# A change to a kernel

A Trainium2 kernel in raw Bass. Each change is traced through the code before it is run; then its result is given, and at the end why.

## The inputs

From the reference program:

~~~python
D_MODEL = 1024
BATCH = 1
SEQ = 512
DEPTH = 2
N_MIXERS = 2
N_A = (DEPTH + 1) // 2
N_B = DEPTH // 2
EPS = 1e-6
M_HEADS = 8
M_DV = D_MODEL // M_HEADS
M_DK = M_DV // 2
M_CHUNK = 128
GATE_CAP = 15.0
A_IN = 2 * M_HEADS * M_DK + 2 * D_MODEL + 2 * M_HEADS
G_CHUNK = 128
G_FFN = 4 * D_MODEL
G_HALF = G_FFN // 2
G_GROUP = 128
G_GROUPS = G_HALF // G_GROUP
FFN_HIDDEN = 4 * D_MODEL
DEPTH_2 = 1
Q_BLOCK = 128
H_A = 8
QK_NOPE = 128
QK_ROPE = 64
V_DIM = 128
Q_LORA = 256
KV_LORA = 128
ROPE_THETA = 10000.0
H_B = 16
KV_B = 4
GROUP = H_B // KV_B
HD_B = 64
WINDOW = 128
NUM_BUCKETS = 32
MAX_DISTANCE = 128
D_FF = 2816
CONV_W = 3
W_IN_SIZES = (Q_LORA, KV_LORA + QK_ROPE, H_B * HD_B, KV_B * HD_B, KV_B * HD_B, D_MODEL, D_MODEL)
W_IN_COLS = sum(W_IN_SIZES)
W_IN_SPLITS = tuple(int(s) for s in np.cumsum(W_IN_SIZES)[:-1])
_drawn_inputs = setup_inputs
def setup_inputs(seed=0):
    out = dict(first_inputs(seed))
    for name, value in second_inputs(seed + 1).items():
        if name != "x":
            out[name + "_2"] = value
    return out
def setup_inputs(seed=0):
    import zlib
    import numpy as np
    out = dict(_drawn_inputs(seed))
    spreads = {}
    factors = {'b_b_in': 7.853,
     'b_ln_g': 3.307,
     'b_ln_b': 8.0,
     'norm1_g_2': 5.248,
     'q_a_norm_g_2': 8.0,
     'kv_a_norm_g_2': 8.0,
     'sinks_2': 8.0,
     'conv_b_2': 19.99,
     'norm2_g_2': 7.882}
    for name, (base, spread) in spreads.items():
        noise = np.random.default_rng([zlib.crc32(name.encode()), seed]).standard_normal(out[name].shape)
        drawn = base * np.exp(spread * noise) if base else spread * noise
        out[name] = __import__('jax').numpy.asarray(drawn.astype(out[name].dtype))
    for name, factor in factors.items():
        out[name] = (out[name] * factor).astype(out[name].dtype)
    return out
~~~

## The kernel

This version passes the check below. Parts that the changes do not touch are left out, as marked.

~~~python
import math
from contextlib import ExitStack
import numpy as np
import concourse.bass as bass
from concourse import mybir
F32 = mybir.dt.float32
F32R = mybir.dt.float32r
I32 = mybir.dt.int32
ALU = mybir.AluOpType
ACT = mybir.ActivationFunctionType
AX = mybir.AxisListType.X
P = 128
S = 512
D = 1024
KB = D // P
NC = S // P
EPS = 1e-6
HID = 4 * D
HEADS = 8
# ... lines 20 to 23 left out
QL, KVL, ROPE = 256, 128, 64
WH, WKV, WD, SPAN = 16, 4, 64, 384
W_IN2 = QL + KVL + ROPE + WH * WD + 2 * WKV * WD + 2 * D
DFF = 2816
FB = DFF // P
TILE = 2048
# ... lines 30 to 34 left out
COL, at = {}, 0
for rows in ROWS:
    for name, n in rows:
        COL.setdefault(name, at)
# ... lines 39 to 45 stand in the diff
for name, tiles, blocks in PHASES:
    T0[name], N0[name] = t, n
    t, n = t + tiles, n + tiles * blocks
TOTAL_Q = n // 4
NORMS = [("x0", 8), ("q_lat", 2), ("kv_lat", 1), ("fin", 1)]
NI = {name: i for i, (name, _) in enumerate(NORMS)}
SQ0 = {name: sum(k for _, k in NORMS[:i]) for i, (name, _) in enumerate(NORMS)}
BOUNDS = {"a_out": 0, "ffn0": 1, "b_out": 2, "ffn1": 3, "out2": 4}
G0 = {"ffn0": 0, "ffn1": HID // P}
GHI0 = {"ffn0": 4, "ffn1": HID // P + 8}
PAIRS = {name: 4 * i for i, name in enumerate(["a_out last", "ffn0 first", "ffn0 last", "b_out last", "ffn1 first",
                                               "ffn1 last", "in2 first", "out2 last"])}
NEXT = {"a_out": "ffn0", "ffn0": "b_in", "b_out": "ffn1", "ffn1": "in2", "out2": "conv"}
HALF = S // 2
ADA_HEAD = 8
# ... lines 61 to 66 stand in the diff
PI_IN = float(np.nextafter(np.float32(math.pi), np.float32(0)))
def program(nc, A, out):
    ctx = ExitStack()
    with ctx:
# ... lines 71 to 75 left out
        region.at = base
# ... lines 77 to 80 left out
        def at(name, reg, shape, dt=F32, off=0):
            return nc.alloc_sbuf_tensor_at(name, shape, dt, offset=place[reg] + off)
# ... lines 83 to 90 left out
        def sem(name):
            if name not in sems:
                sems[name] = ctx.enter_context(nc.semaphore(name))
            return sems[name]
        X = at("x_res", "X", [P, KB, S])
        h_hi = at("h_hi", "H", [P, KB, S], F32R)
        h_lo = at("h_lo", "H", [P, KB, S], F32R, 16384)
        g_hi = at("g_hi", "G", [P, KB, S], F32R)
        g_lo = at("g_lo", "G", [P, KB, S], F32R, 16384)
        Y = at("y_acc", "Y", [P, KB, S])
        raw = [at(f"raw{i}", "RAW", [P, TILE], F32, i * 8192) for i in range(2)]
        w_hi = [at(f"w_hi{i}", "WHI", [P, TILE], F32R, i * 8192) for i in range(2)]
        w_lo = [at(f"w_lo{i}", "WLO", [P, TILE], F32R, i * 8192) for i in range(2)]
        ada_raw = at("ada_raw", "AD", [P, KB, 256])
        T = [at(f"tmp{i}", "T", [P, S], F32, i * 2048) for i in range(4)]
# ... lines 106 to 117 left out
        V = sm("vcols", [P, NCOL])
# ... lines 119 to 127 left out
        bank = [ctx.enter_context(nc.psum_tensor(f"bank{i}", [P, S], F32)) for i in range(8)]
# ... lines 129 to 182 left out
        qb = at("qb", "G", [P, KB, S])
        kb = at("kb", "G", [P, 2, S], F32, 16384)
        vb = at("vb", "G", [P, NC, 256], F32, 20480)
        qlat = at("qlat", "G", [P, 2, S], F32, 24576)
        ckv = at("ckv", "G", [P, 1, S], F32, 28672)
        krope = at("krope", "G", [P, 1, S], F32, 30720)
        qlat_lo = at("qlat_lo", "G", [P, 2, S], F32R, 24576)
        ckv_lo = at("ckv_lo", "G", [P, 1, S], F32R, 28672)
        qlat_hi = at("qlat_hi", "T", [P, 2, S], F32R)
# ... lines 192 to 200 stand in the diff
        sin = at("sin", "C", [P, S], F32, 2048)
        rt = [at(f"rope_tmp{i}", "S2", [P, S], F32, i * 2048) for i in range(2)]
        pos_i = at("pos_i", "Y", [P, S], I32)
# ... lines 204 to 208 left out
        w_bias = [at(f"w_bias{i}", "AD", [P, SPAN], F32, i * 2048) for i in range(2)]
        pt = rt + [at(f"probs_t{i}", "C", [P, S], F32, i * 2048) for i in range(2)]
        wa_p = at("wa_p", "Y", [P, 8, S])
# ... lines 212 to 214 left out
        def by_part(ap):
            x = ap[:, 0:1536].rearrange("p (k h d) -> p k h d", k=2, h=4)
            return x[:, :, :, 0:P], x[:, :, :, P:P + ROPE]
        def parts(ap):
            x = ap[:, 0:1536].rearrange("p (k n) -> p k n", k=2)
            return (x[:, :, 0:4 * P].rearrange("p k (h d) -> p k h d", h=4),
                    x[:, :, 4 * P:768].rearrange("p k (h d) -> p k h d", h=4))
        def r3(slot, kc=KB):
            return raw[slot][:, 0:kc * 256].rearrange("p (k n) -> p k n", k=kc)
        def cols(w, c0, n):
            return w.rearrange("(k p) n -> p k n", p=P)[:, :, bass.ds(c0, n)]
# ... lines 226 to 228 left out
        def f32(ap):
            return ap.bitcast(F32)
        @block.sync
        def _(sp):
            sp.dma_start(cst[:], A["cst"]).then_inc(sem("cst_in"), 16)
# ... lines 234 to 245 left out
            for a in range(ADA_HEAD):
                sp.dma_start(ada_head[a][:], cols(A["ada_w"][0], a * 256, 256)).then_inc(sem(f"ada_head{a // 2}"), 16)
            def tile_in(slot, dst, src, t):
                if t is not None:
                    sp.wait_ge(sem("split_done"), t - 1)
                sp.dma_start(dst, src).then_inc(sem(f"tile_in{slot}"), 16)
# ... lines 252 to 259 left out
            for i in range(2):
                sp.dma_start(gw_raw[:, :, 32 * i:32 * i + 8], cols(w, A_IN - 16 + 8 * i, 8)).then_inc(sem("gates_in"), 16)
# ... lines 262 to 264 left out
            def n_tiles(w, t0, n, c0=0):
                def body(i):
                    for s in range(2):
                        tile_in(s, r3(s), cols(w, (2 * i + s) * 256 + c0, 256), t0 + 2 * i + s)
                loop(sp, n // 2, body)
# ... lines 270 to 280 left out
            sp.dma_start(relb[:], A["rel_bias_2"]).then_inc(sem("t5_in"), 16)
            sp.dma_start(onehot[:], A["onehot"]).then_inc(sem("t5_in"), 16)
            sp.dma_start(bandm[:], A["bandm"]).then_inc(sem("t5_in"), 16)
# ... lines 284 to 286 left out
            sp.dma_start(bin_bc[:], row_bc(A["b_b_in"][:, 2 * D:4 * D])).then_inc(sem("bin_in"), 16)
# ... lines 288 to 291 left out
            sp.dma_start(lng_bc[:], row_bc(A["b_ln_g"])).then_inc(sem("sgu_in"), 16)
            sp.dma_start(lnb_bc[:], row_bc(A["b_ln_b"])).then_inc(sem("sgu_in"), 16)
            sp.dma_start(ws_raw[:], A["b_ws"][0].rearrange("g t s -> t g s")).then_inc(sem("sgu_in"), 16)
            n_tiles(A["b_w_in"][0], T0["b_in"] + 8, 8)
            sp.wait_ge(sem("ln_scaled"), NC)
            sp.dma_start(bs_bc[:].rearrange("p g t -> p (g t)"), row_bc(A["b_bs"])).then_inc(sem("bs_in"), 16)
            w2 = A["b_w_out"][0].rearrange("(g r) n -> r g n", r=D)
            for g in range(2):
                for j in range(4):
                    tile_in(j % 2, r3(j % 2), cols(w2[:, g, :], j * 256, 256), T0["b_out"] + 4 * g + j)
            ffn(1, T0["ffn1"])
            w, t0 = A["w_in_2"][0], T0["in2"]
            tile_in(0, r3(0), cols(w, 0, 256), t0)
            tile_in(1, r3(1)[:, :, 0:192], cols(w, QL, 192), t0 + 1)
            for half in range(2):
# ... lines 307 to 332 stand in the diff
                def ups(i, b0=b0, t0=t0):
                    for s in range(2):
                        tile_in(s, r3(s), cols(A["w_up_2"][0], 256 * i + b0 * P + s * DFF, 256), t0 + 2 * i + s)
                loop(sp, nb // 2, ups)
                t0 += nb
                for j in range(4):
                    src = down[:, b0:b0 + nb, j * 256:j * 256 + 256]
# ... lines 340 to 347 left out
        def _(pe):
            def evacuated(bk, q):
                pe.wait_ge(sem(f"evac{bk}"), q + 1)
            def tile(t, s, q, hi, lo, kc=KB, tok=False, ready=None):
                pe.wait_ge(sem("split_done"), t + 1)
                wh = w_hi[s][:, 0:kc * 256].rearrange("p (k n) -> p k n", k=kc)
                wl = w_lo[s][:, 0:kc * 256].rearrange("p (k n) -> p k n", k=kc)
                for b in range(2):
                    evacuated(2 * s + b, q)
                    for half in range(2 if tok else 1):
                        for k in range(kc):
                            if b == 0 and half == 0:
                                for which, n in ready or []:
                                    pe.wait_ge(which, n + k + 1)
                            if tok:
                                c = 2 * b + half
                                ab = [(hi[:, k, c * P:c * P + P], wh[:, k]), (hi[:, k, c * P:c * P + P], wl[:, k]),
                                      (lo[:, k, c * P:c * P + P], wh[:, k])]
                                o = bank[2 * s + b][:, half * 256:half * 256 + 256]
                            else:
                                bs = slice(b * P, b * P + P)
                                ab = [(wh[:, k, bs], hi[:, k]), (wh[:, k, bs], lo[:, k]), (wl[:, k, bs], hi[:, k])]
                                o = bank[2 * s + b][:]
                            for j, (x, y) in enumerate(ab):
                                mm = pe.matmul(o, x, y, start=(k == 0 and j == 0), stop=(k == kc - 1 and j == 2))
                    mm.then_inc(sem("block_done"), 1)
# ... lines 374 to 421 left out
            def pair(t, q, hi, lo, ready=None, between=None, within=None):
                for half in range(2):
                    hs = slice(half * HALF, half * HALF + HALF)
                    for m in range(4):
                        s, b = m // 2, m % 2
                        if half == 0:
                            pe.wait_ge(sem("split_done"), t + s + 1)
                            evacuated(m, q)
                        wh, wl = (w[s][:, 0:KB * 256].rearrange("p (k n) -> p k n", k=KB) for w in (w_hi, w_lo))
# ... lines 431 to 440 left out
                        mm.then_inc(sem("block_done" if half else "half_done"), 1)
# ... lines 442 to 602 left out
            for i in range(6):
                for s in range(2):
                    tile(2 * i + s, s, i, h_hi, h_lo, tok=i in (2, 3), ready=[(sem("h_ready"), 0)] if i == s == 0 else None)
# ... lines 606 to 614 left out
            pe.matmul(bank[6][0:WH, :], relb[:], onehot[:], start=True, stop=True).then_inc(sem("t5_mm"), 1)
# ... lines 616 to 641 left out
            for half in range(2):
                for s in range(2):
                    m = 2 * s + half
                    if half == 0:
                        pe.wait_ge(sem("split_done"), t0 + s + 1)
                    evacuated(m, q0)
                    wh, wl = (w[s][:].rearrange("p (k n) -> p k n", k=KB) for w in (w_hi, w_lo))
# ... lines 649 to 661 left out
                    mm.then_inc(sem("block_done"), 1)
# ... lines 663 to 684 left out
            t0, q0 = T0["b_out"], N0["b_out"] // 4
            for i in range(6):
                first = i < 4
                tile(t0 + i, i % 2, q0 + i // 2, h_hi if first else g_hi, h_lo if first else g_lo,
                     ready=[(sem("sgu_split"), 0 if first else 8)] if i in (0, 4) else None)
            boundary("b_out", t0 + 6, q0 + 3, g_hi, g_lo)
# ... lines 691 to 712 stand in the diff
                pe.wait_ge(sem("split_done"), t + 1)
                pe.wait_ge(sem("lat_split"), ready)
                for triples, kc in jobs:
                    evacuated(n % 4, n // 4)
                    for k in range(kc):
                        for j, (x, y) in enumerate(triples(k)):
                            mm = pe.matmul(bank[n % 4][:], x, y, start=(k == 0 and j == 0),
                                           stop=(k == kc - 1 and j == 2))
                    mm.then_inc(sem("block_done"), 1)
                    n += 1
            for i in range(2):
                wh, wl = (w[i][:, 0:1536].rearrange("p (k n) -> p k n", k=2) for w in (w_hi, w_lo))
# ... lines 725 to 727 left out
            for i in range(2):
                wh, wl = (w[i][:, 0:1024].rearrange("p (h d) -> p h d", h=4) for w in (w_hi, w_lo))
# ... lines 730 to 760 left out
            def la_pv(u):
                h, c = u // NC, u % NC
                pe.wait_ge(sem("att_pt"), u + 1)
                if c == 0 and h >= 2:
                    pe.wait_ge(sem("la_o"), h - 1)
# ... lines 766 to 769 left out
            units = HEADS * NC
            for u in range(units + LA_LAG + 2):
                if u < units:
# ... lines 773 to 775 left out
                if LA_LAG <= u < units + LA_LAG:
                    turn(0, u - LA_LAG, T[(u - LA_LAG) % 4], NC)
            def wa_span(c):
# ... lines 779 to 792 stand in the diff
                pe.wait_ge(sem("att_pt"), WA0 + u + 1)
                if c == 0 and h >= 4 and h % 2 == 0:
                    pe.wait_ge(sem("wa_o"), h // 2 - 1)
                r0 = 64 * (h % 2)
                kv, ks = h // 4, wa_span(c)
                for i, k in enumerate(ks):
# ... lines 799 to 804 stand in the diff
            for u in range(units + WA_LAG + 2):
                if u < units:
# ... lines 807 to 815 stand in the diff
            boundary("out2", t0 + 2, q0 + 1, h_hi, h_lo)
            def result_turn(b):
                o = bank[4 + b % 4 if b < 7 else 4]
# ... lines 819 to 825 left out
            for b0, nb in CONV:
                def ups(i, t0=t0, q0=q0, b0=b0):
                    for s in range(2):
                        tile(t0 + 2 * i + s, s, q0 + i, h_hi, h_lo, ready=h_halves("out2") if s == 0 and b0 == 0 else None)
                loop(pe, nb // 2, ups)
                t0, q0 = t0 + nb, q0 + nb // 2
                for j in range(4):
# ... lines 833 to 835 left out
                    tile(t0 + j, j % 2, q0 + j // 2, g_hi, g_lo, kc=nb, ready=[(sem("conv_g"), b0 + 2)] if j == 0 else None)
# ... lines 837 to 843 left out
        def _(act):
            def done(s, b, q):
                act.wait_ge(sem("block_done"), 4 * q + 2 * s + b + 1)
            def w_split(u, s, n):
                act.wait_ge(sem(f"tile_in{s}"), 16 * (u + 2))
                act.wait_ge(sem("block_done"), n)
                act.activation(w_hi[s][:], raw[s][:], ACT.Copy).then_inc(sem("hi_done"), 1)
            def step_end(u, s, q):
                w_split(u, s, 4 * q + 2 * s + 2)
            def ada_in(a, layer, piece):
                act.wait_ge(sem("ada_summed"), a)
                act.dma_start(ada_raw[:], cols(A["ada_w"][layer], piece * 256, 256)).then_inc(sem("ada_in"), 16)
# ... lines 856 to 868 left out
            def boundary(name, u, q, y, shift):
# ... lines 870 to 872 left out
                def rs_out(half, n):
                    act.wait_ge(sem(f"rs_ready{half}"), n + 1)
                    act.activation(rs_sb[:, hs[half]], bank[4 * half][:, 0:HALF], ACT.Copy).then_inc(sem(f"rs_out{half}"), 1)
# ... lines 876 to 921 left out
            for b in range(KB):
                act.wait_ge(sem("x_turned"), b + 1)
                act.activation(X[:, b], bank[b % 4][:], ACT.Copy).then_inc(sem("x_copied"), 1)
# ... lines 925 to 930 left out
            for s in range(2):
                act.wait_ge(sem(f"tile_in{s}"), 16)
                act.activation(w_hi[s][:], raw[s][:], ACT.Copy).then_inc(sem("hi_done"), 1)
            ada_in(ADA_HEAD, 0, ADA_HEAD)
            h_split(0)
            def a_in(i, kind, i0):
                for s in range(2):
                    q = i + i0
                    for b in range(2):
# ... lines 940 to 952 left out
                        x.then_inc(sem(f"evac{2 * s + b}"), 1)
# ... lines 954 to 956 left out
            def gate_step(t):
                if t == 0:
                    act.wait_ge(sem("gates_in"), 64)
                    act.activation(gw_hi[:], gw_raw[:], ACT.Copy).then_inc(sem("gw_hi"), 1)
                if 4 <= t < 8:
                    act.wait_ge(sem("k_turned"), t - 3)
                    act.activation(k_tok[:, t - 4], bank[6][:], ACT.Copy).then_inc(sem("k_tok"), 1)
# ... lines 964 to 988 left out
            for c in range(-1, NC):
# ... lines 990 to 995 left out
                for hg in range(2 if c >= 0 else 0):
                    act.wait_ge(sem("m_gated"), 2 * c + hg + 1)
                    act.activation(h_hi[:, hg:8:2, c * P:c * P + P],
                                   T[2 + hg][:].rearrange("p (h t) -> p h t", h=4), ACT.Copy).then_inc(sem("m_hi"), 1)
# ... lines 1000 to 1008 left out
            act.dma_start(t5_dram, bandm[:].unsqueeze(1).broadcast_to([WH, P, 512])).then_inc(sem("t5_out"), 16)
            def ffn(name, ada, shift):
                u0, q0 = T0[name] // 2, N0[name] // 4
                def hidden(m, j, ready, hs=slice(0, S), out_of=None, evac=True):
# ... lines 1013 to 1015 left out
                    if evac:
                        r.then_inc(sem(f"evac{m}"), 1)
# ... lines 1018 to 1020 left out
                    act.activation(g_hi[:, 2 * j + m % 2, hs], t, ACT.Copy).then_inc(sem("ffn_ghi"), 1)
                def group(g, ada=ada, last=False, first=False):
                    if first:
                        for half in range(2):
                            for m in range(4):
                                ready = ((sem("block_done"), 4 * q0 + m + 1) if half
# ... lines 1027 to 1030 left out
                    for j in range(2 if first else 0, 6 if last else 8):
# ... lines 1032 to 1034 left out
                        if j < 4:
                            for b in range(2):
                                act.wait_ge(sem("ffn_g"), G0[name] + 8 * g + 2 * j + b + 1)
                                hidden(2 * s + b, j, (sem("block_done"), 4 * q + 2 * s + b + 1))
# ... lines 1039 to 1048 left out
            def v_gelu(i, s, b):
                m = 2 * s + b
                act.wait_ge(sem(f"evac{m}"), q0 + i + 2)
# ... lines 1052 to 1063 left out
            def b_in_u(i):
                for s in range(2):
                    for b in range(2):
                        m = 2 * s + b
                        done(s, b, q0 + 4 + i)
                        act.activation(u_T[:, bass.ds(4 * i + m, 1), :].rearrange("p a n -> p (a n)"), bank[m][:],
                                       ACT.Gelu, bias=V[:, bass.ds(COL["b_b_in"] + 4 * i + m, 1)])\
                           .then_inc(sem(f"evac{m}"), 1)
                    step_end(u0 + 4 + i, s, q0 + 4 + i)
            loop(act, 4, b_in_u)
            for g in range(NSGU):
# ... lines 1075 to 1077 left out
                act.activation((h_hi if g < 8 else g_hi)[:, g % 8], u_T[:, g], ACT.Copy).then_inc(sem("sgu_hi"), 1)
# ... lines 1079 to 1086 left out
            for i in range(4):
                for s in range(2 if i else 0):
                    for b in range(2):
                        done(s, b, q0 + i)
                        m = 2 * s + b
                        src, scale = bank[m][:], 1.0
                        if i < 3:
                            dst, scale = qb[:, 4 * (i - 1) + m], WD ** -0.5
                        elif s == 0:
                            dst = kb[:, m]
# ... lines 1097 to 1103 stand in the diff
                        for m in range(4):
                            if half:
                                done(m // 2, m % 2, q0)
                            else:
                                act.wait_ge(sem("half_done"), PAIRS["in2 first"] + m + 1)
                            rows = slice(0, 64 if m == 3 else P)
                            dst = [qlat[:, 0], qlat[:, 1], ckv[:, 0], krope[0:64, 0]][m]
                            x = act.activation(dst[:, hs], bank[4 * half + m][rows, hs], ACT.Copy)
                            if half:
                                x.then_inc(sem(f"evac{m}"), 1)
                            if half and m % 2:
                                step_end(u0, m // 2, q0)
# ... lines 1116 to 1144 stand in the diff
            n, u0 = N0["low"], T0["low"] // 2
            for t, blocks in enumerate(LOW):
                for j in range(blocks):
                    act.wait_ge(sem("block_done"), n + 1)
                    if t < 2:
                        dst = qn[:, 4 * t + j] if j < 4 else qr[:, 2 * t + j - 4]
# ... lines 1151 to 1154 left out
                    act.activation(dst, bank[n % 4][:], ACT.Copy).then_inc(sem(f"evac{n % 4}"), 1)
                    n += 1
                w_split(u0 + t // 2, t % 2, n)
            scale = (P + ROPE) ** -0.5
            def turned_out(base, v, n):
# ... lines 1160 to 1162 left out
                act.activation(pt[v % 4][:, 0:n], bank[2 + v % 2][:, 0:n], ACT.Copy).then_inc(sem("att_pt"), 1)
            units = HEADS * NC
            for u in range(units + LA_LAG):
                if u < units:
# ... lines 1167 to 1169 left out
                    act.activation(T[u % 4][:], bank[4 + u % 4][:], ACT.Exp, bias=soft[:, 0, u % 8:u % 8 + 1], scale=scale,
                                   accum_out=soft[:, 1, u % 8:u % 8 + 1]).then_inc(sem("la_exp"), 1)
                if u >= LA_LAG:
                    turned_out(0, u - LA_LAG, S)
            units = WH * NC
            act.wait_ge(sem("la_o"), HEADS)
            for u in range(4, units + WA_LAG):
                h, c = u // NC - 1, u % NC
                if u >= WA_LAG:
                    turned_out(WA0, u - WA_LAG, 256 if (u - WA_LAG) % NC in (0, NC - 1) else SPAN)
                if h < WH and c == 0:
                    act.wait_ge(sem("wa_max"), h + 1)
                    i0 = 4 * (h % 2)
                    for k in range(NC):
                        n, i = 256 if k in (0, NC - 1) else SPAN, i0 + k
                        act.activation(wa_p[:, i, 0:n], wa_p[:, i, 0:n], ACT.Exp, bias=soft[:, 0, i:i + 1],
# ... lines 1186 to 1194 stand in the diff
                step_end(u0, i, q0)
            boundary("out2", u0 + 1, q0 + 1, [X[:, b] for b in range(4, KB)], None)
            def result_copy(b):
                act.wait_ge(sem("res_turned"), b + 1)
                act.activation(x_out[:, :, b * P:b * P + P],
                               bank[4 + b % 4 if b < 7 else 4][:].rearrange("p (c n) -> p c n", c=NC), ACT.Copy)\
                   .then_inc(sem("out_copied"), 1)
            u0, q0 = T0["conv"] // 2, N0["conv"] // 4
            for gi, (b0, nb) in enumerate(CONV):
                def ups(i, u0=u0, q0=q0, b0=b0):
                    for s in range(2):
                        for b in range(2):
                            m = 2 * s + b
                            done(s, b, q0 + i)
                            act.wait_ge(sem("conv_g"), 2 * i + b0 + b + 1)
                            j = s * FB + b0 + 2 * i + b
                            act.activation(T[m][:], bank[m][:], ACT.Identity,
                                           bias=V[:, bass.ds(COL["conv_b_2"] + j, 1)],
                                           scale=V[:, bass.ds(COL["conv_w_2"] + 2 * FB + j, 1)]).then_inc(sem("conv_mid"), 1)
                        if s == 0:
                            for b in range(2):
                                act.wait_ge(sem(f"evac{b}"), q0 + i + 2)
                                act.activation(T[b][:], T[b][:], ACT.Silu).then_inc(sem("conv_silu"), 1)
                        else:
                            for b in range(2):
                                act.wait_ge(sem("conv_prod"), b0 + 2 * i + b + 1)
                                act.activation(g_hi[:, bass.ds(2 * i + b, 1), :].rearrange("p a n -> p (a n)"),
                                               T[2 + b][:], ACT.Copy).then_inc(sem("conv_hi"), 1)
# ... lines 1223 to 1238 left out
            for c in (1, 3):
                act.activation(x_out[:, c], x_out[:, c], ACT.Copy, scale=rstd[:, c:c + 1]).then_inc(sem("out_normed1"), 1)
        @block.vector
        def _(dve):
            def done(s, b, q):
                dve.wait_ge(sem("block_done"), 4 * q + 2 * s + b + 1)
            def w_rest(u, s):
                dve.wait_ge(sem("hi_done"), 2 * u + s + 3)
                dve.tensor_tensor(w_lo[s][:], raw[s][:], f32(w_hi[s][:]), ALU.subtract).then_inc(sem("split_done"), 1)
# ... lines 1248 to 1271 left out
            def make_h(gain, shift):
                dve.wait_ge(sem("rs_ready"), 1)
                def rest(b):
                    dve.wait_ge(sem("hi_ready"), b + 1)
                    dve.scalar_tensor_tensor(h_lo[:, b], T[b % 4][:], mods[:, shift + b:shift + b + 1], f32(h_hi[:, b]),
                                             ALU.add, ALU.subtract).then_inc(sem("h_ready"), 1)
# ... lines 1278 to 1283 left out
            def boundary(name, q, y, add, y_gain_, gain, shift):
# ... lines 1285 to 1287 left out
                def y_out(half, m):
                    if half:
                        done(m // 2, m % 2, q)
                    else:
                        dve.wait_ge(sem("half_done"), PAIRS[name + " last"] + m + 1)
# ... lines 1293 to 1297 left out
                    if half == 0:
                        i.then_inc(sem(f"evac{m}"), 1)
# ... lines 1300 to 1387 left out
                dve.wait_ge(sem("split_done"), T0[NEXT[name]] + 2)
# ... lines 1389 to 1394 left out
            def y_block(s, b, q, y, add, squared=False, first=False, last=False):
                done(s, b, q)
                m = 2 * s + b
                if add:
                    dve.tensor_tensor(y, y, bank[m][:], ALU.add).then_inc(sem(f"evac{m}"), 1)
                else:
                    dve.tensor_copy(y, bank[m][:]).then_inc(sem(f"evac{m}"), 1)
# ... lines 1402 to 1412 left out
            for b in range(4):
                dve.sem_inc(sem(f"evac{b}"), 1)
            dve.sem_inc(sem("ffn_g"), 4)
            dve.sem_inc(sem("conv_g"), 2)
# ... lines 1417 to 1439 left out
            dve.wait_ge(sem("split_done"), 2)
            def a_in(i, i0=0, gate=False):
                for s in range(2):
# ... lines 1443 to 1446 left out
                    if gate:
                        for b in range(2):
                            m = 2 * s + b
                            dve.wait_ge(sem(f"evac{m}"), i + i0 + 2)
# ... lines 1451 to 1546 left out
            for c in range(NC):
# ... lines 1548 to 1596 left out
                for hg in range(2):
                    dve.wait_ge(sem("m_hi"), 2 * c + hg + 1)
                    dve.tensor_tensor(h_lo[:, hg:8:2, cs], v4(T[2 + hg]), f32(h_hi[:, hg:8:2, cs]),
                                      ALU.subtract).then_inc(sem("mix_out"), 1)
# ... lines 1601 to 1610 left out
            dve.tensor_tensor(bandm[:], bank[6][0:WH, :], bandm[:], ALU.add).then_inc(sem("t5_row"), 1)
# ... lines 1612 to 1667 left out
            def v_biased(i, m):
                bias = bin_bc[:, bass.ds((2 * i + m // 2) * 256, 256)].unsqueeze(1).broadcast_to([P, 2, 256])
                dve.tensor_tensor(T[m][:].rearrange("p (c n) -> p c n", c=2),
                                  bank[m][:].rearrange("p (c n) -> p c n", c=2), bias, ALU.add)\
                   .then_inc(sem(f"evac{m}"), 1)
            dve.drain()
            for b in range(2):
                for s in range(2):
                    dve.wait_ge(sem("block_done"), 4 * q0 + 2 * b + s + 1)
# ... lines 1677 to 1717 left out
            def sgu_rest(g):
                dve.wait_ge(sem("sgu_hi"), g + 1)
                dve.tensor_tensor((h_lo if g < 8 else g_lo)[:, g % 8], u_T[:, g], f32((h_hi if g < 8 else g_hi)[:, g % 8]),
                                  ALU.subtract).then_inc(sem("sgu_split"), 1)
# ... lines 1722 to 1734 left out
            for i in range(6):
# ... lines 1736 to 1739 left out
                w_rest(u0 + i // 2, s)
            boundary("b_out", q0 + 3, [Y[:, b] for b in range(4, KB)], True, ycol[:, 2], hcol[:, 3], 48 + 24)
            ffn("ffn1", False, ycol[:, 3], col("norm1_g_2", 0, 8), None)
# ... lines 1743 to 1751 stand in the diff
            dve.drain()
            dve.tensor_copy(ang_k[:], ang_i[:])
            dve.drain()
# ... lines 1755 to 1758 left out
                src = ang_r
            dve.tensor_scalar(ang_r[:], ang_r[:], PI_IN, -PI_IN, ALU.min, ALU.max)
            dve.drain()
# ... lines 1762 to 1785 stand in the diff
                    dve.tensor_tensor(x, y, f32(hi), ALU.subtract)
                dve.drain().then_inc(sem("split_done"), 1)
            for t in range(4):
                w_rest(T0["low"] // 2 + t // 2, t % 2)
# ... lines 1790 to 1797 left out
            scale = (P + ROPE) ** -0.5
            units = HEADS * NC
            for u in range(units + LA_LAG + 4):
# ... lines 1801 to 1807 left out
                if 1 <= u <= units:
# ... lines 1809 to 1811 left out
                    dve.drain()
                    dve.tensor_scalar(T[v % 4][:], T[v % 4][:], soft[:, 2, i:i + 1], None, ALU.mult).then_inc(sem("att_p"), 1)
                v = u - LA_LAG - 3
# ... lines 1815 to 1821 stand in the diff
                h, c = u // NC, u % NC
                if u < units:
                    n, b0 = 256 if c in (0, NC - 1) else SPAN, P if c == 0 else 0
                    dve.wait_ge(sem("att_s"), WA0 + u + 1)
# ... lines 1826 to 1832 stand in the diff
                    dve.drain()
                    dve.tensor_reduce(soft[:, 0, i0:i0 + 4:3], wa_p[:, i0:i0 + 4:3, 0:256], AX, ALU.max)
                    dve.tensor_reduce(soft[:, 0, i0 + 1:i0 + 3], wa_p[:, i0 + 1:i0 + 3, 0:SPAN], AX, ALU.max)
# ... lines 1836 to 1838 left out
                if 1 <= h <= WH and c == 2:
# ... lines 1840 to 1845 left out
                    for k in range(NC):
                        n, i = 256 if k in (0, NC - 1) else SPAN, i0 + k
                        dve.tensor_scalar(wa_p[:, i, 0:n], wa_p[:, i, 0:n], soft[:, 2, i:i + 1], None, ALU.mult)\
                           .then_inc(sem("att_p"), 1)
# ... lines 1850 to 1862 stand in the diff
                    y_block(i, b, q0, X[:, 2 * i + b], True, True, i == b == 0)
                w_rest(u0, i)
            boundary("out2", q0 + 1, [X[:, b] for b in range(4, KB)], True, None, col("norm2_g_2", 0, 8), None)
            u0, q0 = T0["conv"] // 2, N0["conv"] // 4
            for gi, (b0, nb) in enumerate(CONV):
                def ups(i, u0=u0, q0=q0, b0=b0):
                    for s in range(2):
                        for b in range(2):
                            m = 2 * s + b
                            j = s * FB + b0 + 2 * i + b
                            dve.wait_ge(sem("conv_mid"), 2 * b0 + 4 * i + m + 1)
# ... lines 1874 to 1877 left out
                            dve.scalar_tensor_tensor(T[m][:, 0:S - 1], bank[m][:, 1:S], w2, T[m][:, 0:S - 1],
                                                     ALU.mult, ALU.add).then_inc(sem(f"evac{m}"), 1)
                        if s == 1:
                            dve.drain()
                            for b in range(2):
                                dve.wait_ge(sem("conv_silu"), b0 + 2 * i + b + 1)
                                dve.tensor_tensor(T[2 + b][:], T[b][:], T[2 + b][:], ALU.mult).then_inc(sem("conv_prod"), 1)
                            for b in range(2):
                                dve.wait_ge(sem("conv_hi"), b0 + 2 * i + b + 1)
                                gh, gl = (x[:, bass.ds(2 * i + b, 1), :].rearrange("p a n -> p (a n)") for x in (g_hi, g_lo))
                                dve.tensor_tensor(gl, T[2 + b][:], f32(gh), ALU.subtract).then_inc(sem("conv_g"), 1)
# ... lines 1889 to 1891 left out
                last = gi == len(CONV) - 1
# ... lines 1893 to 1908 left out
        def _(pool):
# ... lines 1910 to 1912 left out
            def boundary(name, t):
# ... lines 1914 to 1919 left out
                def w_rest(s):
                    pool.wait_ge(sem("hi_done"), t + s + 1)
                    pool.tensor_tensor(w_lo[s][:], raw[s][:], f32(w_hi[s][:]), ALU.subtract).then_inc(sem("split_done"), 1)
# ... lines 1923 to 1941 left out
            for s in range(2):
                pool.wait_ge(sem("hi_done"), s + 1)
                pool.tensor_tensor(w_lo[s][:], raw[s][:], f32(w_hi[s][:]), ALU.subtract).then_inc(sem("split_done"), 1)
# ... lines 1945 to 1954 left out
            for b in range(4):
                pool.wait_ge(sem(f"evac{b}"), N0["b_out"] // 4 + 1)
# ... lines 1957 to 1974 left out
    half = ROPE // 2
# ... lines 1976 to 2002 left out
~~~

## The check

Each version is built for the chip and then run in the instruction-level simulator with its race detector on. The run must end, and the outputs must be finite and agree with the reference within bounds. A version can fail by a data race, a semaphore race, a deadlock, NaN or inf, wrong values, a read of memory that it has not written, or a refusal by the build. The simulator fills memory that was never written with NaN and refuses most reads of bytes that still belong to an earlier tile.

## Change 1, to the kernel above

~~~diff
--- before.py
+++ after.py
@@ -39,7 +39,7 @@
         at += n
 NCOL = at
 PHASES = [("a_in", 12, 2), ("a_out", 4, 2), ("ffn0", 32, 2), ("b_in", 16, 2), ("b_out", 8, 2), ("ffn1", 32, 2),
-          ("in2", 16, 2), ("low", 4, 7), ("out2", 4, 2), ("conv", 34, 2)]
+          ("in2", 8, 2), ("low", 4, 7), ("gates", 8, 2), ("out2", 4, 2), ("conv", 34, 2)]
 LOW = [6, 6, 8, 8]
 CONV = [(0, 8), (8, 8), (16, 6)]
 T0, N0, t, n = {}, {}, 0, 0
@@ -61,6 +61,8 @@
 ADA_BY_PE = (3,)
 LA_LAG, WA_LAG = 2, 7
 WA0 = HEADS * NC
+GATE_TILES = [(half, j) for j in range(4) for half in (1, 0)]
+GATE0 = QL + KVL + ROPE + WH * WD + 2 * WKV * WD
 TWO_PI = 2 * math.pi
 PI_PARTS = [6.28125, math.floor((TWO_PI - 6.28125) * 2 ** 20) / 2 ** 20]
 PI_PARTS.append(TWO_PI - sum(PI_PARTS))
@@ -192,9 +194,10 @@
         ckv_hi = at("ckv_hi", "T", [P, 1, S], F32R, 4096)
         diag2 = at("diag2", "S2", [P, S])
         kbs = at("kb_swapped", "G", [P, 2, S], F32, 24576)
-        sig = at("sig", "U", [P, 2 * KB, S])
-        qn = at("qn", "H", [P, KB, S])
-        kn = at("kn", "H", [P, KB, S], F32, 16384)
+        qn = at("qn", "U", [P, KB, S])
+        kn = at("kn", "U", [P, KB, S], F32, 16384)
+        mix = at("mix", "U", [P, KB, S])
+        gate_t = at("gate_t", "U", [P, 8, S], F32, 16384)
         vl = at("v_lat", "Y", [P, NC, D])
         qr = at("qr", "AD", [P, 4, S])
         cos = at("cos", "C", [P, S])
@@ -307,26 +310,38 @@
                 sp.wait_ge(sem(f"h_ready{half}"), 8 * BOUNDS["ffn1"] + 8)
             sp.dma_start(pos_i[:], row_bc(A["positions_2"])).then_inc(sem("second_in"), 16)
             sp.dma_start(sink[:], row_bc(A["sinks_2"])).then_inc(sem("second_in"), 16)
-            n_tiles(w, t0 + 2, 14, QL + KVL + ROPE)
+            n_tiles(w, t0 + 2, 6, QL + KVL + ROPE)
             t0 = T0["low"]
             for i in range(2):
                 src = cols(A["w_q_b_2"][0], i * 768, 768)
                 tile_in(i, raw[i][:, 0:1536].rearrange("p (k n) -> p k n", k=2), src, t0 + i)
             for i in range(2):
                 tile_in(i, raw[i][:, 0:1024], A["w_kv_b_2"][0][:, i * 1024:i * 1024 + 1024], t0 + 2 + i)
-            n_tiles(A["w_out_2"][0], T0["out2"], 2)
+            def gate_tile(g):
+                half, j = GATE_TILES[g]
+                tile_in(g % 2, r3(g % 2), cols(w, GATE0 + half * D + j * 256, 256), T0["gates"] + g)
+            for g in range(2):
+                gate_tile(g)
             sp.wait_ge(sem("evac3"), N0["in2"] // 4 + 2)
             sp.dma_start(krope[64:128], krope[0:64]).then_inc(sem("krope_in"), 16)
             sp.wait_ge(sem("block_done"), N0["low"] + sum(LOW))
             for i in range(2):
                 sp.dma_start(kbs[64 * i:64 * i + 64], kb[64 - 64 * i:128 - 64 * i]).then_inc(sem("kbs_in"), 16)
+            for g in range(2, 4):
+                gate_tile(g)
             sp.wait_ge(sem("la_o"), HEADS)
             for h in range(WH):
                 if h >= 2:
                     sp.wait_ge(sem("wa_biased"), 4 * (h - 1))
                 skew = bass.AP(tensor=t5_dram.tensor, offset=h * P * 512 + 127, ap=[[511, P], [1, SPAN]])
                 sp.dma_start(w_bias[h % 2][:], skew).then_inc(sem(f"bias_in{h % 2}"), 16)
-            n_tiles(A["w_out_2"][0], T0["out2"] + 2, 2, 512)
+                if h % 2 and h >= 3:
+                    g = 4 + (h - 3) // 2
+                    if g < 8:
+                        gate_tile(g)
+                    else:
+                        tile_in(g % 2, r3(g % 2), cols(A["w_out_2"][0], (g - 8) * 256, 256), T0["out2"] + g - 8)
+            tile_in(1, r3(1), cols(A["w_out_2"][0], 768, 256), T0["out2"] + 3)
             down = A["w_down_2"][0].rearrange("(k p) n -> p k n", p=P)
             t0 = T0["conv"]
             for b0, nb in CONV:
@@ -691,22 +706,20 @@
             ffn("ffn1", "b_out", False)
             t0, q0 = T0["in2"], N0["in2"] // 4
             pair(t0, q0, h_hi, h_lo, "ffn1", *second_norm("ffn1"))
-            for i in range(1, 4):
-                for s in range(2):
-                    tile(t0 + 2 * i + s, s, q0 + i, h_hi, h_lo, tok=(i == 3 and s == 1))
+            for s in range(2):
+                tile(t0 + 2 + s, s, q0 + 1, h_hi, h_lo)
             stats("q_lat", [T[0], T[1]])
             pe.wait_ge(sem("sq_ready"), SQ0["kv_lat"] + 1)
             for c in range(NC):
                 mm = pe.matmul(bank[4][:, c:c + 1], T[2][:, c * P:c * P + P], ones[:, 0:1], start=(c == 0),
                                stop=(c == NC - 1), skip_group_check=True)
             mm.then_inc(sem("sq_used"), 1)
-            tile(t0 + 8, 0, q0 + 4, h_hi, h_lo)
+            tile(t0 + 4, 0, q0 + 2, h_hi, h_lo)
             spread("q_lat")
             spread("kv_lat", bank[5][:], diag2)
-            tile(t0 + 9, 1, q0 + 4, h_hi, h_lo)
-            with pe.Fori(1, 4) as i:
-                for s in range(2):
-                    tile(t0 + 8 + 2 * i + s, s, q0 + 4 + i, h_hi, h_lo)
+            tile(t0 + 5, 1, q0 + 2, h_hi, h_lo)
+            tile(t0 + 6, 0, q0 + 3, h_hi, h_lo)
+            tile(t0 + 7, 1, q0 + 3, h_hi, h_lo, tok=True)
             t0, n = T0["low"], N0["low"]
             def low(s, t, jobs, ready):
                 nonlocal n
@@ -779,14 +792,14 @@
                 return list(range(max(0, c - 1), min(NC, c + 2)))
             def wa_scores(u):
                 h, c = u // NC, u % NC
-                if u >= 4:
-                    pe.wait_ge(sem("wa_biased"), u - 3)
+                if u >= 3:
+                    pe.wait_ge(sem("wa_biased"), u - 2)
                 kv = h // 4
                 r = slice(64 * (h % 2), 64 * (h % 2) + 64)
                 keys = (kb if kv % 2 == h % 2 else kbs)[r, kv // 2, :]
                 ks = wa_span(c)
                 n = len(ks) * P
-                pe.matmul(bank[4 + u % 4][:, 0:n], qb[r, h // 2, c * P:c * P + P], keys[:, ks[0] * P:ks[0] * P + n],
+                pe.matmul(bank[4 + u % 3][:, 0:n], qb[r, h // 2, c * P:c * P + P], keys[:, ks[0] * P:ks[0] * P + n],
                           start=True, stop=True).then_inc(sem("att_s"), 1)
             def wa_pv(u):
                 h, c = u // NC, u % NC
@@ -799,6 +812,21 @@
                     mm = pe.matmul(bank[(h // 2) % 2][r0:r0 + 64, c * P:c * P + P], vb[:, k, kv * 64:kv * 64 + 64],
                                    pt[u % 4][:, i * P:i * P + P], start=(i == 0), stop=(i == len(ks) - 1))
                 mm.then_inc(sem("att_pv"), 1)
+            def gate_step_k(n):
+                i, k = n // KB, n % KB
+                g, b = i // 2, i % 2
+                s = g % 2
+                if k == 0:
+                    if b == 0:
+                        pe.wait_ge(sem("split_done"), T0["gates"] + g + 1)
+                    if i:
+                        last = N0["gates"] + i - 1
+                        pe.wait_ge(sem(f"evac{last % 4}"), last // 4 + 2)
+                wh, wl = (w[s][:].rearrange("p (k n) -> p k n", k=KB)[:, k, b * P:b * P + P] for w in (w_hi, w_lo))
+                for j, (x, y) in enumerate([(wh, h_hi[:, k]), (wh, h_lo[:, k]), (wl, h_hi[:, k])]):
+                    mm = pe.matmul(bank[7][:], x, y, start=(k == 0 and j == 0), stop=(k == KB - 1 and j == 2))
+                if k == KB - 1:
+                    mm.then_inc(sem("block_done"), 1)
             pe.wait_ge(sem("kbs_in"), 32)
             units = WH * NC
             pe.wait_ge(sem("la_o"), HEADS)
@@ -807,9 +835,13 @@
                     wa_scores(u)
                 if WA_LAG + 2 <= u:
                     wa_pv(u - WA_LAG - 2)
+                if u < units:
+                    gate_step_k(2 * u)
                 if WA_LAG <= u < units + WA_LAG:
                     v = u - WA_LAG
                     turn(WA0, v, wa_p[:, v % 8], len(wa_span(v % NC)))
+                if u < units:
+                    gate_step_k(2 * u + 1)
             t0, q0 = T0["out2"], N0["out2"] // 4
             for i in range(2):
                 tile(t0 + i, i % 2, q0 + i // 2, h_hi, h_lo, ready=[(sem("mixed"), 0)] if i == 0 else None)
@@ -1097,7 +1129,19 @@
                         else:
                             dst = vb[:, 2 * b:2 * b + 2, :].rearrange("p c n -> p (c n)")
                         act.activation(dst, src, ACT.Copy, scale=scale).then_inc(sem(f"evac{m}"), 1)
-                    step_end(u0 + i, s, q0 + i)
+                    if i < 3:
+                        step_end(u0 + i, s, q0 + i)
+                        continue
+                    act.wait_ge(sem(f"tile_in{s}"), 16 * (u0 + i + 2))
+                    done(s, 1, q0 + i)
+                    for x, y in zip(parts(w_hi[s]), by_part(raw[s])):
+                        act.activation(x, y, ACT.Copy)
+                    act.drain().then_inc(sem("hi_done"), 1)
+                if i == 2:
+                    for j in range(3):
+                        act.wait_ge(sem("lat_normed"), j + 1)
+                        act.activation([qlat_hi[:, 0], qlat_hi[:, 1], ckv_hi[:, 0]][j],
+                                       [qlat[:, 0], qlat[:, 1], ckv[:, 0]][j], ACT.Copy).then_inc(sem("lat_hi"), 1)
                 if i == 0:
                     for half in range(2):
                         hs = slice(half * HALF, half * HALF + HALF)
@@ -1116,29 +1160,6 @@
                     act.drain()
                     for j, x in enumerate([qlat[:, 0], qlat[:, 1], ckv[:, 0]]):
                         act.activation(T[j][:], x, ACT.Square).then_inc(sem("sq_ready"), 1)
-            def gates(i, low=False):
-                for s in range(2):
-                    for b in range(2):
-                        m = 2 * s + b
-                        done(s, b, q0 + 4 + i)
-                        act.activation(sig[:, bass.ds(4 * i + m, 1), :].rearrange("p a n -> p (a n)"), bank[m][:],
-                                       ACT.Sigmoid).then_inc(sem(f"evac{m}"), 1)
-                    if not low:
-                        step_end(u0 + 4 + i, s, q0 + 4 + i)
-                        continue
-                    act.wait_ge(sem(f"tile_in{s}"), 16 * (u0 + 4 + i + 2))
-                    done(s, 1, q0 + 4 + i)
-                    for x, y in zip(parts(w_hi[s]), by_part(raw[s])):
-                        act.activation(x, y, ACT.Copy)
-                    act.drain().then_inc(sem("hi_done"), 1)
-            gates(0)
-            for j in range(3):
-                act.wait_ge(sem("lat_normed"), j + 1)
-                act.activation([qlat_hi[:, 0], qlat_hi[:, 1], ckv_hi[:, 0]][j], [qlat[:, 0], qlat[:, 1], ckv[:, 0]][j],
-                               ACT.Copy).then_inc(sem("lat_hi"), 1)
-            with act.Fori(1, 3) as i:
-                gates(i)
-            gates(3, True)
             act.wait_ge(sem("angles"), 1)
             act.activation(sin[:], ang_r[:], ACT.Sin)
             act.activation(cos[:], ang_c[:], ACT.Sin).then_inc(sem("sincos"), 1)
@@ -1186,9 +1207,20 @@
                                        accum_out=soft[:, 1, i:i + 1])
                     act.activation(soft[:, 3, i0:i0 + 4], soft[:, 0, i0:i0 + 4], ACT.Exp, bias=sink[:, h:h + 1])
                     act.drain().then_inc(sem("wa_exp"), 1)
+                if u % NC == 0 and u <= units:
+                    i = u // NC - 1
+                    n = N0["gates"] + i
+                    act.wait_ge(sem("block_done"), n + 1)
+                    if i >= 8:
+                        act.wait_ge(sem("gate_used"), 2 * (i // 4 - 2) + i % 2 + 1)
+                    act.activation(gate_t[:, i % 8], bank[7][:], ACT.Tanh, scale=0.5).then_inc(sem("gate_tanh"), 1)
+                    act.wait_ge(sem("gate_tanh"), i + 1)
+                    act.sem_inc(sem(f"evac{n % 4}"), 1)
+                    if i % 2:
+                        w_split((T0["gates"] + i // 2) // 2, i // 2 % 2, n + 1)
             for b in range(KB):
                 act.wait_ge(sem("mix_ready"), b + 1)
-                act.activation(h_hi[:, b], sig[:, b], ACT.Copy).then_inc(sem("mix_hi"), 1)
+                act.activation(h_hi[:, b], mix[:, b], ACT.Copy, scale=0.5).then_inc(sem("mix_hi"), 1)
             u0, q0 = T0["out2"] // 2, N0["out2"] // 4
             for i in range(2):
                 y_squares(i, [X[:, 2 * i + b] for b in range(2)])
@@ -1743,9 +1775,8 @@
             u0, q0 = T0["in2"] // 2, N0["in2"] // 4
             dve.wait_ge(sem("second_in"), 32)
             dve.tensor_copy(pos_f[:], pos_i[:])
-            for i in range(4):
-                for s in range(2):
-                    w_rest(u0 + i, s)
+            for s in range(2):
+                w_rest(u0, s)
             dve.tensor_scalar(pos_f[:], pos_f[:], inv_freq, None, ALU.mult)
             dve.drain()
             dve.tensor_scalar(ang_i[:], pos_f[:], 1.0 / TWO_PI, None, ALU.mult)
@@ -1762,24 +1793,23 @@
             dve.scalar_tensor_tensor(ang_c[:], ang_r[:], -1.0, ang_r[:], ALU.mult, ALU.min)
             dve.drain()
             dve.tensor_scalar(ang_c[:], ang_c[:], TWO_PI / 4, None, ALU.add).then_inc(sem("angles"), 1)
+            for s in range(2):
+                w_rest(u0 + 1, s)
             variance("q_lat", QL)
             diagonal("q_lat")
             variance("kv_lat", KVL, bank[4][:, 0:NC])
             diagonal("kv_lat", diag2)
-            w_rest(u0 + 4, 0)
+            w_rest(u0 + 2, 0)
             dve.wait_ge(sem("rs_ready"), NI["kv_lat"] + 1)
             for x, gain, r in [(qlat[:, 0], col("q_a_norm_g_2", 0), RS), (qlat[:, 1], col("q_a_norm_g_2", 1), RS),
                                (ckv[:, 0], col("kv_a_norm_g_2"), bank[5])]:
                 dve.scalar_tensor_tensor(x, x, gain, r[:], ALU.mult, ALU.mult).then_inc(sem("lat_normed"), 1)
-            w_rest(u0 + 4, 1)
+            w_rest(u0 + 2, 1)
             for j in range(3):
                 dve.wait_ge(sem("lat_hi"), j + 1)
                 o, x, hi = [(qlat_lo[:, 0], qlat[:, 0], qlat_hi[:, 0]), (qlat_lo[:, 1], qlat[:, 1], qlat_hi[:, 1]),
                             (ckv_lo[:, 0], ckv[:, 0], ckv_hi[:, 0])][j]
                 dve.tensor_tensor(o, x, f32(hi), ALU.subtract).then_inc(sem("lat_split"), 1)
-            with dve.Fori(1, 3) as i:
-                for s in range(2):
-                    w_rest(u0 + 4 + i, s)
             for s in range(2):
                 dve.wait_ge(sem("hi_done"), T0["low"] + s + 1)
                 for x, y, hi in zip(parts(w_lo[s]), by_part(raw[s]), parts(w_hi[s])):
@@ -1815,7 +1845,7 @@
                 if v >= 0 and v % NC == NC - 1:
                     h = v // NC
                     dve.wait_ge(sem("att_pv"), v + 1)
-                    dve.tensor_tensor(sig[:, h], sig[:, h], bank[h % 2][:], ALU.mult).then_inc(sem("la_o"), 1)
+                    dve.tensor_copy(mix[:, h], bank[h % 2][:]).then_inc(sem("la_o"), 1)
             dve.wait_ge(sem("second_in"), 32)
             units = WH * NC
             for u in range(units + WA_LAG + 4):
@@ -1826,7 +1856,7 @@
                     dve.wait_ge(sem(f"bias_in{h % 2}"), 16 * (h // 2 + 1))
                     if u >= 8:
                         dve.wait_ge(sem("att_turned"), WA0 + u - 7)
-                    dve.tensor_tensor(wa_p[:, u % 8, 0:n], bank[4 + u % 4][:, 0:n], w_bias[h % 2][:, b0:b0 + n], ALU.add)\
+                    dve.tensor_tensor(wa_p[:, u % 8, 0:n], bank[4 + u % 3][:, 0:n], w_bias[h % 2][:, b0:b0 + n], ALU.add)\
                        .then_inc(sem("wa_biased"), 1)
                 if u < units and c == NC - 1:
                     i0 = 4 * (h % 2)
@@ -1850,13 +1880,22 @@
                 v = u - WA_LAG - 3
                 if v >= 0 and v % (2 * NC) == 2 * NC - 1:
                     b = v // (2 * NC)
+                    ib = 4 * (b // 2) + b % 2
+                    dve.wait_ge(sem("gate_tanh"), ib + 3)
+                    g_b, g_a = gate_t[:, ib % 8], gate_t[:, (ib + 2) % 8]
+                    dve.scalar_tensor_tensor(mix[:, b], g_a, 1.0, mix[:, b], ALU.add, ALU.mult)
                     dve.wait_ge(sem("att_pv"), WA0 + v + 1)
-                    dve.tensor_tensor(sig[:, 8 + b], sig[:, 8 + b], bank[b % 2][:], ALU.mult).then_inc(sem("wa_o"), 1)
+                    dve.scalar_tensor_tensor(g_b, g_b, 1.0, bank[b % 2][:], ALU.add, ALU.mult).then_inc(sem("wa_o"), 1)
                     dve.drain()
-                    dve.tensor_tensor(sig[:, b], sig[:, b], sig[:, 8 + b], ALU.add).then_inc(sem("mix_ready"), 1)
+                    dve.tensor_tensor(mix[:, b], mix[:, b], g_b, ALU.add).then_inc(sem("mix_ready"), 1)
+                    dve.drain().then_inc(sem("gate_used"), 1)
+                if 10 <= u and (u - 10) % 8 == 0 and (u - 10) // 8 < 8:
+                    g = (u - 10) // 8
+                    w_rest((T0["gates"] + g) // 2, g % 2)
             for b in range(KB):
                 dve.wait_ge(sem("mix_hi"), b + 1)
-                dve.tensor_tensor(h_lo[:, b], sig[:, b], f32(h_hi[:, b]), ALU.subtract).then_inc(sem("mixed"), 1)
+                dve.scalar_tensor_tensor(h_lo[:, b], mix[:, b], 0.5, f32(h_hi[:, b]), ALU.mult, ALU.subtract)\
+                   .then_inc(sem("mixed"), 1)
             u0, q0 = T0["out2"] // 2, N0["out2"] // 4
             for i in range(2):
                 for b in range(2):
~~~

### Trace

1. The diff, hunk by hunk.
   - PHASES: "in2" shrinks to 8 tiles and a new "gates" phase of 8 tiles sits between "low" and "out2".
   - Constants: `GATE_TILES`, `GATE0`.
   - Buffers: `sig` goes. `qn`/`kn` move from H to U. `mix` is at U+0 and `gate_t` at U+16384.
   - SP: 6 in2 tiles remain. Gate tiles 0 and 1 come early, 2 and 3 after kbs, 4 to 7 and then out2 tiles among the bias loads.
   - PE in2: tiles 2 to 7 unrolled.
   - PE WA: score banks become `4 + u % 3`; `gate_step_k` works in bank 7; two calls are added per trip.
   - ACT in2: `gates` is removed, and the latent copies and low-layout splits move into the i loop.
   - ACT WA: tanh into `gate_t`, `evac` increments, `w_split`; the final copy is scaled by 0.5.
   - DVE: `w_rest` calls are redistributed, `la_o` comes from a copy, gate products are added, and `gate_used` and `w_rest` join the WA loop.

2. Phase numbers. T0: in2 104, low 112, gates 116, out2 124, conv 128. N0: in2 208, low 224, gates 252, out2 268. Low has 6+6+8+8 = 28 blocks, so 224+28 = 252, and 16 gate blocks end at 268. As before, low plus the rest of in2 reaches 268, so out2 onward keeps its numbers. 252 % 4 = 0, so gate block i uses `evac{i % 4}`. This closes.

3. Does moving `qn` and `kn` to U clash with `mix` and `gate_t`? `mix[:, h]` covers the bytes of `qn[:, h]`. It is written after `dve.wait_ge(sem("att_pv"), v + 1)` for the head's last chunk, and that product depends on all scores of head h. `gate_t` covers `kn`; ACT writes it only after `act.wait_ge(sem("la_o"), HEADS)`. The layout is 8·512·4 = 16384 bytes each, which fits the old `sig` extent of 32768. Both close. H now keeps `h_hi` and `h_lo` alive, which the gate matmuls need.

4. In2 reordering. Can the latent chain stall? DVE splits tiles 106 and 107 (`w_rest(u0, s)`), then 108 and 109, then 110 after the variances, then 111. PE tile 109 needs `split_done` 110, which is met before 110 is split. ACT's i = 2, s = 0 produces the hi half of tile 110 from block counts of tile 108, which PE issues before the spreads. `lat_normed` needs `rs_ready` from `spread("kv_lat", ...)`, issued before tile 109, and ACT reaches its `lat_normed` wait after tile 109. The low-layout splits at i = 3 supply `hi_done` for 112 and 113. No cycle.

5. Gate weight tiles 116 and 117: who splits them? `w_rest(u, s)` waits `hi_done >= 2u+s+3`, so it handles the tile two ahead. The loop `for t in range(4)` on T0["low"] therefore handles 114 to 117. PE's wait for 117 at i = 0 is met there. In the WA loop, `w_rest` at u = 10 handles tile 118, whose hi half ACT makes at i = 1 (its trip u = 8). PE first needs tile 118 at i = 4, trip u = 16. The distances are workable if ACT finishes trip 8.

6. Score banks. `wa_scores(u)` writes `bank[4 + u % 3]` after `wa_biased >= u - 2`, meaning scores 0 to u-3 are consumed, and u-3 is the previous user of that bank. Bank 7 is then free of scores. Its last LA user was an `Exp` read, finished before `la_o` 8. This closes.

7. Gate values. sigmoid(x) = 0.5·(1 + tanh(x/2)). ACT uses `scale=0.5`, DVE adds 1.0 to each gate, and the common 0.5 is applied at `h_hi` and again in the `h_lo` subtraction. `GATE_TILES` starts with half 1, so block 4j+{0,1} is the second gate and 4j+{2,3} the first. `ib = 4 * (b // 2) + b % 2` matches, and `gate_tanh >= ib + 3` covers block ib+2. The reuse wait for i = 8 is `gate_used` 1, the user of blocks 0 and 2. The arithmetic closes.

8. Pacing of the single accumulator bank. PE runs two k steps per trip, so block i occupies trips 4i to 4i+3. At trip u = 4(i+1), `gate_step_k(2 * u)` has k = 0 and waits for the evacuation of block i: `pe.wait_ge(sem(f"evac{last % 4}"), last // 4 + 2)`. ACT gives that increment in its trip u = 4(i+1), under `if u % NC == 0 and u <= units`.
   - First: PE trip 4 waits `evac0 >= 252 // 4 + 2 = 65`. ACT trip 4 has no `turned_out` (4 < 7). It waits `wa_max` 1 and `block_done` 253, both reachable from PE trips 0 to 3. ACT increments `evac0`, and PE proceeds.
   - PE trip 7 does `gate_step_k(14)` with no evac wait, then turn v = 0, then finishes block 1 with `gate_step_k(15)`. ACT trip 7 does `turned_out` for v = 0.

9. Trip 8, where both lags meet. PE order is `wa_scores(8)`, no `wa_pv` (8 < 9), `gate_step_k(16)`, then `turn(WA0, 1, ...)`. In `gate_step_k(16)`, i = 2, k = 0 and last = 253, so the wait is `evac1 >= 63 + 2 = 65`.
   ACT order in trip 8 is first `turned_out(WA0, u - WA_LAG, ...)` with v = 1, then the exps for h = 1, and last the gate block i = 1 with `act.sem_inc(sem(f"evac{n % 4}"), 1)`, n = 253.
   Could `evac1` already be 65? It starts at 1 and gains one per block n ≡ 1 mod 4. Blocks 1 to 249 give 63, so it stands at 64; only block 253 brings 65. Out2 confirms the scale: after gate blocks 253, 257, 261 and 265 it is 68, equal to `q + 1` with q = 67.

10. Does `turned_out` for v = 1 truly need PE's turn 1? Its wait lines (1160 to 1162) are left out. The printed line copies `bank[2 + v % 2]` to `pt`, which is the turn's output, so ordered use needs turn v complete. DVE's `att_turned >= WA0 + u - 7` at reuse shows that `att_turned` counts turns. Turn 1 is printed only in PE trip 8, after the gate wait.
    Thus PE holds at `evac1 >= 65`, which ACT raises only after `turned_out` 1, and ACT holds for turn 1, which stands behind PE's wait. The Trainium skill (PSUM page) calls the ScalarE queue strict FIFO, and in the TensorE page the reorder window pulls only LDWEIGHTS ahead while matmuls stay in program order. Neither side can step past its wait.

11. Could another engine break it? DVE neither increments `evac1` here nor performs turns. SP only loads tiles and biases here. Pool's printed parts do neither. DVE soon stalls as well, since no further scores, turns or `hi_done` arrive. The cycle depends on no timing.

12. Remaining tail. The final `h_hi` overwrite follows ACT's `block_done` wait for gate block 15 at trip 64, so the last gate reads of H are finished. That part is ordered but lies beyond the stall.

13. Weighing. Layout, numbering, split distances and gate arithmetic hold. The placement of the first gate step before the turn in PE's trip, against ACT's `turned_out` before the gate evacuation, forms a cycle at u = 8 on every schedule. The wait inside `turned_out` is an unseen link; were it missing, the result would be a race rather than a pass. Forecast: a deadlock between PE and ACT in the window-attention loop.

Verdict before the run: it deadlocks (chance of passing: 4 in 100).

### Result

The version failed with a data race.

~~~text
RaceCondition: Single-core race (core 0)
READ(pos_f_160) without proper synchronization with prior op WRITE(pos_f_160) which is DVE instruction #1325, but this READ is only synchronized with DVE instructions through #1324.
Prior Instruction I-16098 : DVE TensorCopy wait:S[second_in]>=32 out=[dt.float32@pos_f_160_set:[[512, 128], [1, 512]]] in=[dt.int32@pos_i_159_set:[[512, 128], [1, 512]]] 
Current Instruction I-16103 : DVE TensorScalarPtr out=[dt.float32@pos_f_160_set:[[512, 128], [1, 512]]] in=[dt.float32@pos_f_160_set:[[512, 128], [1, 512]], dt.float32@cst_sb_84_set+512:[[513, 128], [1, 1]]] op0=AluOpType.mult reverse0=False op1=AluOpType.bypass reverse1=False apply_transpose=False is_tensor_scalar_addr=False is_scalar_tensor_tensor=False is_tensor_tensor_scan=False negate_second_output=False 
~~~

## Trying a fix

The message names a DVE `tensor_copy` into `pos_f` (#1325) and the `tensor_scalar` that reads it, ordered only through #1324. The change cut the `w_rest` calls between them from eight to two. Those two wait for the hi halves of tiles 106 and 107, which ACT makes after the blocks of 104 and 105, whose splits precede the copy. The old third call waited for tile 108, behind PE's use of tile 106, whose split followed the copy, so order came by chance. A drain before the read supplies it directly and keeps the new spacing. The other printed DVE reads moved here have a drain or a chained wait. Steps 9 and 10 of the trace find a further fault: turn 1 stands behind `evac1 >= 65`. Both gate steps must follow the turn.

~~~diff
--- before.py
+++ after.py
@@ -836,10 +836,9 @@
                 if WA_LAG + 2 <= u:
                     wa_pv(u - WA_LAG - 2)
-                if u < units:
-                    gate_step_k(2 * u)
                 if WA_LAG <= u < units + WA_LAG:
                     v = u - WA_LAG
                     turn(WA0, v, wa_p[:, v % 8], len(wa_span(v % NC)))
                 if u < units:
+                    gate_step_k(2 * u)
                     gate_step_k(2 * u + 1)
             t0, q0 = T0["out2"], N0["out2"] // 4
@@ -1778,4 +1777,5 @@
             for s in range(2):
                 w_rest(u0, s)
+            dve.drain()
             dve.tensor_scalar(pos_f[:], pos_f[:], inv_freq, None, ALU.mult)
             dve.drain()
~~~

The drain finishes the copy before `pos_f` is read. With the turn first, ACT's `turned_out` at u = 8 can finish and raise `evac1`; the same holds at every fourth trip. Each block still ends in trip 4i+3, so `block_done`, `evac` and `split_done` counts stay unchanged. DVE's `w_rest` at u = 10 follows ACT's trip 8, and SP's loads keep ahead of the biases. The main risk is a buffer overlap or a wait in left-out lines. Chance of passing: 77 in 100.

The patched version passed the check.

The pass confirms that the patched version has neither fault in the simulator; the patched version was not run on a chip. The drain cures the race; where it stands it also waits for both `w_rest` subtractions, which the read does not need. "Both gate steps must follow the turn" is too strong: only `gate_step_k(2 * u)` stood before it, and ACT's gate block ahead of `turned_out` should also break the cycle. That cycle rests on a left-out wait; its hunk was not tested alone.

## Why change 1 failed

A DVE read needs proven completion of the DVE write, as the check's message requires. Before the change, the third split's wait gave that proof through ACT and PE. The Trainium skill (VectorE page) agrees that the automatic DRAIN does not make same-engine read-after-write safe, but in its measured cases one intervening DVE op removed the stale reads. Two subtractions stand here, so by that measurement a chip may well have read the right values; the measurement is not a proof of order, and the check asks for one.

The trace in hindsight. Step 4 stopped short: its statements about the latent chain hold, but it missed the fault. It asked only "Can the latent chain stall?", assumed that a moved split matters only to its consumers, and never visited the `pos_f` copy and multiply around the shortened loop. Tracing each remaining `hi_done` wait back to the split that feeds it would have shown the lost ordering.

Step 13 ranked the PE/ACT cycle first, yet the `pos_f` pair runs earlier, in the in2 phase, so its race stops the run.

The cycle in steps 9 and 10 is likely a real second fault, though no run showed it: the count recounts to 64 before block 253, PE needs 65, and ACT's increment follows `turned_out` for v = 1. The patched version does not have it. It issues turn 1 before the gate wait, and block 253 is already finished in PE's trip 7, so ACT can pass `turned_out` and raise `evac1` to 65.

To carry over. When a change moves or removes waiting calls between two instructions of one engine, trace each remaining wait back to see whether it still proves the earlier write complete for the later read.
